# A change to a kernel

A Trainium2 kernel in raw Bass. Each change is traced through the code before it is run; then its result is given, and at the end why.

## The inputs

From the reference program:

~~~python
D_MODEL = 1024
BATCH = 1
SEQ = 1024
DEPTH = 2
N_MIXERS = 2
N_LRU_LAYERS = (DEPTH + N_MIXERS - 1) // N_MIXERS
N_RWKV_LAYERS = DEPTH // N_MIXERS
D_RNN = 1280
LRU_BLOCKS = 10
LRU_BLOCK = D_RNN // LRU_BLOCKS
CONV_WIDTH = 4
LRU_C = 8.0
LRU_MIN_RAD = 0.9
LRU_MAX_RAD = 0.999
RW_HEAD = 64
RW_HEADS = D_MODEL // RW_HEAD
LORA_DECAY = 64
LORA_AAA = 64
LORA_MV = 32
LORA_GATE = 160
N_SHIFT_MIX = 6
RW_GN_EPS = 64e-5
D_FF = ((8 * D_MODEL // 3 + 255) // 256) * 256
D_PLE = 256
RMS_EPS = 1e-6
_first_inputs = first_inputs
_narrow_inputs = first_inputs
DEPTH_2 = 1
CONV_WIDTH_2 = D_MODEL
CONV_SIZE = 31
SSM_WIDTH = D_MODEL // 2
SSM_GROUP = 16
SSM_GROUPS = SSM_WIDTH // SSM_GROUP
SSM_STATE = 64
DT_MIN = 0.001
DT_MAX = 0.1
LN_EPS = 1e-5
IN_SPLITS = (2 * CONV_WIDTH_2, CONV_WIDTH_2, SSM_WIDTH, SSM_WIDTH, D_MODEL, D_MODEL)
IN_WIDTH = sum(IN_SPLITS)
IN_OFFSETS = [int(v) for v in np.cumsum(IN_SPLITS)[:-1]]
_drawn_inputs = setup_inputs
def setup_inputs(seed=0):
    out = dict(first_inputs(seed))
    for name, value in second_inputs(seed + 1).items():
        if name != "x":
            out[name + "_2"] = value
    return out
def setup_inputs(seed=0):
    import zlib
    import numpy as np
    out = dict(_drawn_inputs(seed))
    spreads = {}
    factors = {'conv_b_2': 5.302,
     'conv_ln_gain_2': 3.648,
     'conv_ln_bias_2': 8.0,
     'ssm_lambda_re_2': 64.0,
     'ssm_lambda_im_2': 40.872,
     'ssm_log_dt_2': 44.208,
     'ssm_b_re_2': 57.296,
     'ssm_b_im_2': 58.672,
     'ssm_c_re_2': 58.928,
     'ssm_c_im_2': 56.64,
     'b_ssm_glu_2': 61.1,
     'post_norm_gain_2': 3.592}
    for name, (base, spread) in spreads.items():
        noise = np.random.default_rng([zlib.crc32(name.encode()), seed]).standard_normal(out[name].shape)
        drawn = base * np.exp(spread * noise) if base else spread * noise
        out[name] = jnp.asarray(drawn.astype(out[name].dtype))
    for name, factor in factors.items():
        out[name] = (out[name] * factor).astype(out[name].dtype)
    return out
~~~

## The kernel

This version passes the check below. Parts that the changes do not touch are left out, as marked.

~~~python
import numpy as np
import concourse.bass as bass
from concourse import mybir
from contextlib import ExitStack
P = 128
T = 1024
HALF = 512
D = 1024
DT = D // P
RNN = 1280
RT = RNN // P
FF = 2816
# ... lines 13 to 21 left out
CHUNK = 64
HEAD = 64
TAPS = 31
SSM_G, SSM_P, SSM_H = 32, 64, 16
SC = 8
SN = T // SC
SQ = SSM_G // 2
SU = SSM_G * SSM_H // P
# ... lines 30 to 48 left out
    def at(self, n):
        return self.base + n
    def passed(self, n):
        self.base += n
# ... lines 53 to 59 left out
def build(nc, A, out, stop=None, start=None):
    fp32, r32 = mybir.dt.float32, mybir.dt.float32r
# ... lines 62 to 64 left out
    with ctx:
# ... lines 66 to 93 left out
            def at(self, name, shape, dt, kib):
                return nc.alloc_sbuf_tensor_at(name, shape, dt, offset=self.base + int(kib * 1024))
# ... lines 96 to 121 left out
        decay8 = sb("ssm_decay8", [P, SQ])
        wraw, whi, wlo = [], [], []
        ps = [ctx.enter_context(nc.psum_tensor(f"ps{s}", [P, 2, HALF], fp32)) for s in "ABCD"]
        flat = [p[:, :, :].rearrange("p a b -> p (a b)") for p in ps]
        ident, mean = const[:, 0, :], const[:, 1, :]
        def after(name, n):
            s = sig(name)
            return s.sem, s.at(n)
        def tick(name, by=1):
            return sig(name).sem, by
        def passed(counts):
            for name, n in counts.items():
                sig(name).passed(n)
# ... lines 135 to 145 left out
        class Flow:
# ... lines 147 to 167 left out
            def extra(self, bank=None):
                if bank is None:
                    bank = self.next_bank
                    self.next_bank = (bank + 1) % 4
                self.bank_of.append(bank)
                self.nth.append(self.uses[bank])
                self.uses[bank] += 1
                return len(self.bank_of) - 1
# ... lines 176 to 211 left out
            def flat(self, turn):
                return flat[self.bank_of[turn]]
            def half(self, turn, h):
                return ps[self.bank_of[turn]][:, h, :]
            def free(self, turn):
                return after(f"ps_out_{self.bank_of[turn]}", self.nth[turn])
            def freed(self, turn):
                return after(f"ps_out_{self.bank_of[turn]}", self.nth[turn] + 1)
            def out(self, turn):
                return tick(f"ps_out_{self.bank_of[turn]}")
            def enter(self, pe, turn):
                if self.nth[turn] > 0:
                    pe.wait_ge(*self.free(turn))
            def begin(self, pe, n):
                pe.wait_ge(*after("w_lo", n + 1))
                self.enter(pe, self.turn_of[n])
            def product(self, pe, n, k, xh, xl, free=None):
                kt, t = self.strips[n][1], self.turn_of[n]
                for wp, xp in ((whi, xh), (whi, xl), (wlo, xh)):
                    for h in range(2):
                        mm = pe.matmul(self.half(t, h), wp[n % 3][:, k, :], xp[:, h * HALF:(h + 1) * HALF],
                                       start=(k == 0 and wp is whi and xp is xh), stop=(k == kt - 1 and wp is wlo))
                if k == kt - 1:
                    mm.then_inc(*tick("w_mm"))
                elif free is not None:
                    mm.then_inc(*tick(free))
            def whole(self, pe, n, xs, free=None):
                self.begin(pe, n)
                for k in range(self.strips[n][1]):
                    self.product(pe, n, k, *xs[k], free)
# ... lines 242 to 250 left out
            def passed(self):
                n, j = len(self.strips), len(self.loads)
                passed({"w_in_0": 16 * ((j + 1) // 2), "w_in_1": 16 * (j // 2), "w_hi": n, "w_lo": n, "w_mm": n})
                passed({f"ps_out_{a}": n for a, n in enumerate(self.uses)})
# ... lines 255 to 312 left out
        class Fast:
# ... lines 314 to 359 left out
            def product(self, pe, q, i, ready=None):
# ... lines 361 to 403 left out
            def passed(self):
                n = len(self.units)
                passed({f"q_in_{k}": 16 * n for k in range(4)})
                passed({"q_sum": 4 * n, "q_x": n, "q_p": n, "q_u": n, "q_c22": 2 * n, "q_7a": n})
# ... lines 408 to 497 left out
            def passed(self):
                passed({"n_sq": DT, "n_sum": DT - 1, "n_raw": 12, "n_t": 20, "n_hi": 22, "n_lo": 12, "n_late": 4,
                        "n_norm": 1, "n_rms": 1})
# ... lines 501 to 544 left out
            def passed(self):
                passed({"n_sq": DT, "n_sum": DT - 1, "n_raw": 12, "n_t": 16, "n_hi": 16, "n_lo": 12, "n_late": 4,
                        "n_norm": 1, "n_rms": 1})
        HX = dram("ffn_x", [len(FAST_GROUPS), 7, P, 4, HALF])
        class FastFeed:
# ... lines 550 to 585 left out
            def emit(self, block, tail, ahead=3):
# ... lines 587 to 652 left out
                def _(act):
                    def silu(q, z):
                        act.wait_ge(*after("q_g", 2 * q + z + 1))
                        act.activation(g[:, :, z, :], g[:, :, z, :], ACT.Silu).then_inc(*tick("q_silu"))
                    def stored(q):
# ... lines 658 to 874 left out
            def passed(self):
                n, out = self.inner, self.count - self.inner
                passed({"p_in": 16, "p_hi": 1, "p_lo": 1, "gate_act": DT, "ple_done": DT, "q_g": 2 * n, "q_silu": 2 * n,
                        "q_v": n, "q_h": 2 * n, "q_t": 4 * n, "hx_g": 32 * n, "hx_e": 16 * n, "hx_s": 16 * n,
                        "q_c11": out, "q_efree": out, "q_sfree": out, "x7_hi": 21, "x7_lo": 21})
                passed({f"x7_in_{i}": 48 for i in range(7)})
# ... lines 881 to 916 left out
            def passed(self):
                passed({"tail_sq": DT, "tail_sum": DT - 1, "tail_mean": 1, "tail_r": 1})
# ... lines 919 to 929 left out
        ROT_ = dram("ssm_rotd", [SU, P, 2 * 4 * SN])
# ... lines 931 to 933 left out
        class SsmPrepare:
# ... lines 935 to 976 left out
            def feed_through(self, pe, c):
                W, turn = self.W, self.gd_turn[c]
                cq = self.cq[:, :, :, :, :].rearrange("p z q i h -> p z q (i h)")
# ... lines 980 to 1020 left out
            def on_vector(self, dve):
                W, lam, bc, v, pw, pv, rp, bb, rot = self.W, self.lam, self.bc, self.v, self.pw, self.pv, self.rp, self.bb, self.rot
                self.chain = Chain(dve, sig("sp_chain"))
                ch = self.chain
# ... lines 1025 to 1091 left out
                def turned(a, b):
                    if a == 0:
                        ch(dve.tensor_copy(rp[:, 0, 0, :], V["cs"]))
                        ch(dve.tensor_copy(rp[:, 0, 1, :], V["sn"]))
                    for i in range(a, b):
                        cmul(rp[:, i + 1, 0, :], rp[:, i + 1, 1, :], rp[:, i, 0, :], rp[:, i, 1, :], rp[:, i, 0, :], rp[:, i, 1, :],
                             V["t"], V["t2"])
                def states_in(c):
# ... lines 1100 to 1105 left out
                    br, bi = (bb[:, z, at, :].unsqueeze(2).to_broadcast(dims) for z in range(2))
# ... lines 1107 to 1168 left out
            def passed(self):
                passed({"sp_in": 48, "sp_dt": 1, "sp_angle": 1, "sp_mag": 1, "sp_sin": 2, "sp_chain": self.chain.n, "sp_rot": 1})
                passed({n: SU for n in ("sp_va", "sp_bt_mm", "sp_cq", "sp_gd_mm", "sp_gd")})
                passed({n: 16 * SU for n in ("sp_bt_out", "sp_cq_out", "sp_rot_out", "sp_gd_out")})
                passed({"h_kept": 16 * DT})
# ... lines 1174 to 1180 left out
        class ScanRoom:
            def __init__(self, at):
# ... lines 1183 to 1198 left out
                early, late = at("sc_Gx", [P, 2, DT, CHUNK], fp32, 180.25), at("sc_Gy", [P, 2, DT, CHUNK], fp32, 168.25)
                self.Gx = [early[:, 0, :, :], early[:, 1, :, :], late[:, 0, :, :], late[:, 1, :, :]]
        class TimeMixIn:
# ... lines 1202 to 1323 left out
            def emit(self, block, last_read):
                W, xh, xl, tail, xs, at = self.W, self.xh, self.xl, self.tail, self.xs, self.at
                xn, mu1, qt, t, pre, stage = self.xn, self.mu1, self.qt, self.t, self.pre, self.stage
                at_lora, stored, prepare, scan = self.at_lora, self.stored, self.prepare, self.scan
# ... lines 1328 to 1639 left out
                def _(dve):
# ... lines 1641 to 1643 left out
                    def normed(k):
                        dve.scalar_tensor_tensor(out=xn[:, k, LEAD1:LEAD1 + T], in0=H[:, k, :], scalar=pcol("norm_mix1", k),
                                                 in1=root, op0=ALU.mult, op1=ALU.mult).then_inc(*tick("tm_x"))
# ... lines 1647 to 1778 left out
            def passed(self):
                n = len(self.stored)
                passed({f"tm_out_{s}": 16 * ((n - s + 2) // 3) for s in range(3)})
                passed({"tm_x": DT, "tm_hi": 4 * DT, "tm_lo": 4 * DT, "mx_t": 3 * DT, "mx_x": 3 * DT, "x_free": 3 * (DT - 1),
                        "lora_act": 3, "lora_pre": 3, "lora_hi": 3, "lora_lo": 3, "w_scaled": 6, "tm_lead": 1, "op_consts": 3, "mu1": 2,
                        "op_q": 4 * DT, "g_mm": 6, "g_low": 2})
                passed({n: DT for n in ("sa_mm", "op_sq", "op_ab", "op_s", "op_p", "op_pi", "op_pc", "op_k2", "op_rk", "op_n2", "op_rksum",
                                        "op_log", "op_root", "op_kk", "op_b")})
                passed({f"op_{n}_in_{z}": 16 * DT // 2 for n in "rv" for z in range(2)})
                passed({f"op_out_{n}_{z}": 16 * DT // 2 for n in ("rr", "ks", "aa", "ab", "vv") for z in range(2)})
                passed({"op_out_rr_0": 16})
        @stage
        def first_layer():
            PART = (5, 5)
            with ExitStack() as c:
# ... lines 1794 to 1858 left out
                tail = SquareSum(W, rms[:, 1, :], square[:, :])
# ... lines 1860 to 1873 left out
                with nc.Block() as block:
# ... lines 1875 to 2036 left out
                    def _(dve):
# ... lines 2038 to 2080 left out
                        def conv(n):
                            if n > 0:
                                dve.wait_ge(*after("conv", 4 * n))
                            dve.tensor_copy(rec[:, 0:3], col(9, n).to_broadcast([P, 3])).then_inc(*tick("rec_lead"))
# ... lines 2085 to 2167 left out
        def rwkv_scan(QD, pc, o, room):
# ... lines 2169 to 2181 left out
            def half(e):
                return slice(e * HEAD, (e + 1) * HEAD)
# ... lines 2184 to 2236 left out
            def place(key):
                return 4 + turn[key] % RING
            def used(t):
                return sum(incs[t % RING:t:RING])
            def enter(pe, key):
                t = turn[key]
                if t >= RING:
                    pe.wait_ge(*after(f"ring_{t % RING}", used(t)))
            def out(key):
                return tick(f"ring_{turn[key] % RING}")
# ... lines 2247 to 2249 left out
            with nc.Block() as block:
# ... lines 2251 to 2412 left out
                def _(act):
                    def w_out(w):
# ... lines 2415 to 2421 left out
                        act.activation(part(Wt[l][:, :, :], l, 0), part(eight[i % 2], l, 0), ACT.Copy).then_inc(*tick("sc_W"))
                    def to_xx(n):
# ... lines 2424 to 2426 left out
                        for e in range(2):
                            act.activation(XX[half(e), n % 4, 0, :, :], G[half(1 - e), n % 4, e, :, 0:CHUNK], ACT.Copy).then_inc(*tick("sc_raw"))
                    def to_gx(n):
# ... lines 2430 to 2433 left out
                        for e in range(2):
                            act.activation(Gx[n % 4][half(1 - e), :, :], G[half(1 - e), n % 4, e, :, 0:CHUNK], ACT.Copy).then_inc(*tick("sc_raw"))
                    def time_out(p, name, e, a):
                        dst = UV if name == "V" else BK
                        act.wait_ge(*after("pe_time", 3 * p + 1 + ("K", "B", "V").index(name)))
                        if p >= 2:
                            act.wait_ge(*(after("pe_y", 2 * p - 2) if name == "V" else after("pe_S", 2 * p - 3 + a)))
                        act.activation(dst[half(1 - e if name == "B" else e), (2 * p + a) % 4, e, :, :],
                                       eight[place(("time", p, name, e))][half(a), :, :], ACT.Copy).then_inc(*out(("time", p, name, e)))
                    def z_out(n):
# ... lines 2444 to 2446 left out
                        act.activation(Z[:, n % 2, :, :], eight[place(("Z", n))], ACT.Copy).then_inc(*out(("Z", n)))
# ... lines 2448 to 2451 left out
                    def y_out(n):
                        act.wait_ge(*after("pe_y", n + 1))
                        act.activation(o[:, :, n * CHUNK:(n + 1) * CHUNK], eight[place(("y", n))], ACT.Copy).then_inc(*out(("y", n)))
# ... lines 2455 to 2492 left out
                def _(pl):
# ... lines 2494 to 2496 left out
                    def begin(n):
                        x = XX[:, n % 4, 0, :, :]
                        pl.wait_ge(*after("sc_raw", 4 * n + 2))
                        pl.tensor_tensor(x, x, by_m(sfirst[:, :]), ALU.mult).then_inc(*tick("sc_first"))
                        pl.wait_ge(*after("sc_first", n + 1))
                        pl.tensor_tensor(x, x, by_m(seye[:, :]), ALU.add).then_inc(*tick("sc_eye_added"))
# ... lines 2503 to 2525 left out
                def _(dve):
# ... lines 2527 to 2542 left out
                    def turned(n):
                        dve.wait_ge(*after("sc_eye_added", n + 1))
                        turn_over(n, "sc_turned")
# ... lines 2546 to 2558 left out
                    def u_out(n):
                        dve.wait_ge(*after("pe_U", n + 1))
                        dve.tensor_copy(UV[half(0), n % 4, 1, :, :], eight[place(("U", n))][half(0), :, :]).then_inc(*out(("U", n)))
                    def state_out(n):
# ... lines 2563 to 2565 left out
                        dve.tensor_tensor(grown[:, :, :], eight[place(("S", n))], S[:, a, :, :], ALU.add).then_inc(*out(("S", n)))
# ... lines 2567 to 2595 left out
        class TimeMixOut:
# ... lines 2597 to 2604 left out
            def emit(self, block, Y, fast):
# ... lines 2606 to 2664 left out
                def _(act):
# ... lines 2666 to 2680 left out
                    def high(k):
                        act.wait_ge(*after("ro_gated", k + 1))
                        act.activation(self.hi[:, k, :], o[:, k, :], ACT.Copy).then_inc(*tick("ro_hi"))
# ... lines 2684 to 2768 left out
            def passed(self):
                passed({n: DT for n in ("ro_sum", "ro_sq", "ro_var", "ro_root", "ro_n", "ro_b", "ro_gated", "ro_hi", "ro_lo")})
                passed({f"ro_bn_in_{k}": 16 * ((DT - k + 2) // 3) for k in range(3)})
                passed({"h_back_a": 16 * 6, "h_back_b": 16 * 2})
# ... lines 2773 to 2821 left out
            def passed(self):
                passed({"tail_sq": 2 * DT, "tail_sum": 2 * DT - 2, "tail_mean": 2, "tail_r": 2, "tail_g2": 2, "tail_weight": 1})
        ZC, GC, GS, XD = (dram(f"hyd_{n}", [DT, P, T]) for n in ("zc", "gc", "gs", "x"))
        U_, ZS = (dram(f"hyd_{n}", [SU, P, T]) for n in ("u", "zs"))
        class HybridIn:
            LEAD = TAPS - 1
            AT_ONCE = 7
            def __init__(self, W, xh, xl, tail, room):
# ... lines 2830 to 2839 left out
                row = {"ca": 0, "cb": 8, "zc": 16, "u": 24, "zs": 28, "gc": 32, "gs": 40}
                self.at = []
                for j, (kind, i) in enumerate(self.order):
                    self.at.append(W.strip(A["hybrid_in"][row[kind] + i, :, :], DT))
                    if j == len(self.order) - 4:
# ... lines 2845 to 2850 stand in the diff
                W, order, at, number = self.W, self.order, self.at, self.number
# ... lines 2852 to 2857 stand in the diff
                func = {"zc": ACT.Silu, "u": ACT.Copy, "zs": ACT.Silu, "gc": ACT.Sigmoid, "gs": ACT.Sigmoid}
                @block.sync
                def _(sp):
                    W.load(sp, at[4])
                    for m in range(DT):
# ... lines 2863 to 2884 stand in the diff
                    W.begin(pe, at[0])
                    W.begin(pe, at[1])
                    for k in range(DT):
                        pe.wait_ge(*after("x12_lo", k + 1))
                        W.product(pe, at[0], k, *xs[k])
                        W.product(pe, at[1], k, *xs[k])
# ... lines 2891 to 2900 left out
                    for k in range(6, DT):
                        W.product(pe, at[-4], k, *xs[k])
                    W.whole(pe, at[-3], xs)
                    W.whole(pe, at[-2], xs)
                    W.enter(pe, self.var_turn)
                    pe.wait_ge(*after("ln_squares", DT - 1))
# ... lines 2907 to 2913 stand in the diff
                        act.wait_ge(*(after("ln_c", k + 1) if k < DT - 1 else W.freed(self.mean_turn)))
# ... lines 2915 to 2918 left out
                    tail.scalar_root(act, 0)
                    act.wait_ge(*after("w_mm", last_read + 1))
                    for m in range(DT):
                        act.wait_ge(*after("x12", m + 1))
                        act.activation(xh[:, m, :], tmp[m % 2], ACT.Copy).then_inc(*tick("x12_hi"))
                    tail.scalar_root(act, 1)
                    for key, n in zip(order, at):
# ... lines 2926 to 2932 left out
                        elif kind != "ca":
                            j = stored.index(key)
                            if j >= 4:
                                act.wait_ge(*after(f"hy_out_{j % 4}", 16 * (j // 4)))
                            act.activation(stage[:, j % 4, :], W.flat(t), func[kind]).then_inc(*W.out(t))
                            act.wait_ge(*W.freed(t))
                            act.dma_start(dst[kind][i, :, :], stage[:, j % 4, :]).then_inc(*tick(f"hy_out_{j % 4}", 16))
                        W.hi(act, n + 3)
                        if n == at[-4]:
# ... lines 2942 to 2951 stand in the diff
                def _(pl):
                    W.lo(pl, at[2])
                @block.vector
                def _(dve):
# ... lines 2956 to 3045 left out
                    dve.wait_ge(*after("ln_root", 1))
# ... lines 3047 to 3057 stand in the diff
        def second_layer():
            with ExitStack() as c:
# ... lines 3060 to 3080 left out
                ph, pl_ = at("ple1_ph", [P, PLE_T, T], r32, 72), at("ple1_pl", [P, PLE_T, T], r32, 80)
                square, sg = at("hy_square", [P, T], fp32, 88), at("hy_sg", [P, T], fp32, 92)
                st = at("hy_stage", [P, 4, T], fp32, 96)
                cu = at("hy_cu", [P, 2, TAPS - 1 + T], fp32, 120)
# ... lines 3085 to 3092 stand in the diff
                X = LateOperand(W, "norm_ffn1", fh, fl, fr, None, rms[:, 0, :], rms[:, 1, :])
                Z = Operand(W, 0, "norm_ple1", zh, zl, rms[:, 0, :], up[:, :], gate[:, :], rms[:, 1, :])
# ... lines 3095 to 3098 left out
                tail = Tail(W, (rms[:, 1, :], p[:, 0, :]), (square[:, :], p[:, 1, :]), weight[:, :])
# ... lines 3100 to 3112 left out
                tail.passed()
                W.passed()
                operands_passed(1)
        @stage
        def hybrid():
# ... lines 3118 to 3128 stand in the diff
                weight_ring(lambda name, shape, dt: at(name, shape, dt, ring_at[name]))
                g1 = at("hb_g", [P, T], fp32, 164)
                g = (rs[:, :], g1[:, :])
                zc = [t[:, j, :] for t in (sq, gg) for j in range(2)]
                ys, cs, ms = ([(h[:, k, :], l[:, k, :]) for k in range(n)] for h, l, n in ((yh, yl, SU), (ch, cl, DT), (mh, ml, DT)))
# ... lines 3134 to 3142 left out
                with nc.Block() as block:
                    tail = SsmTail(W, yh, rs[:, :])
                    ssm(block, at, rooms[2], y, tail)
                    @block.sync
                    def _(sp):
                        def load_zc(k):
                            if k == 0:
                                sp.wait_ge(*after("se", SU))
                            if k >= 4:
                                sp.wait_ge(*after("ln_y", k - 3))
                            sp.dma_start(zc[k % 4], ZC[k, :, :]).then_inc(*tick(f"zc_in_{k % 4}", 16))
                        def load_gg(j):
                            sp.wait_ge(*(W.freed(W.turn_of[(at_co + at_so)[j - 2]]) if j >= 2 else after("ln_y", DT + j - 1)))
# ... lines 3156 to 3166 left out
                        sp.wait_ge(*after("pe_yt", SU))
                        sp.dma_start(zs[:, :, :], ZS.rearrange("k p t -> p k t")).then_inc(*tick("zs_in", 16))
# ... lines 3169 to 3178 left out
                        for m in range(DT):
                            sp.wait_ge(*after("result", m + 1))
                            sp.dma_start(out[:, m, :], H[:, m, :]).then_inc(*tick("stored", 16))
                        sp.wait_ge(*after("stored", 16 * DT))
                    @block.tensor
                    def _(pe):
                        for m in range(0, SU, 2):
                            if m == 0:
# ... lines 3187 to 3189 left out
                                pe.wait_ge(*after("sy_t", SU - 1))
# ... lines 3191 to 3194 left out
                            else:
                                pe.wait_ge(*after("sy_t", SU))
# ... lines 3197 to 3222 left out
                    def _(act):
# ... lines 3224 to 3231 left out
                        def y_high(m):
                            act.wait_ge(*after("glu_z", m + 1))
                            act.wait_ge(*after("w_mm", at_glu[-1] + 1))
                            act.activation(yh[:, m, :], y[:, m, :], ACT.Copy).then_inc(*tick("y_hi"))
# ... lines 3236 to 3243 stand in the diff
                                W.hi(act, 4)
# ... lines 3245 to 3255 left out
                        for m in range(DT):
                            W.hi(act, at_so[m] + 2)
                            act.wait_ge(*after("co_added", m + 1))
                            act.activation(mh[:, m, :], H[:, m, :], ACT.Copy).then_inc(*tick("m_hi"))
# ... lines 3260 to 3274 left out
                    def _(pl):
                        W.lo(pl, 1)
                        pl.wait_ge(*after("pe_yc", SU))
                        W.lo(pl, at_wo[-1])
                    @block.vector
                    def _(dve):
                        def y_low(z, m):
                            dve.wait_ge(*after("y_hi", SU * z + m + 1))
                            dve.tensor_tensor(yl[:, m, :], y[:, m, :], yh[:, m, :].bitcast(fp32), ALU.subtract).then_inc(*tick("y_lo"))
# ... lines 3284 to 3287 left out
                        def c_low(k):
                            dve.wait_ge(*after("c_hi", k + 1))
# ... lines 3290 to 3297 stand in the diff
                        for k in range(4, DT):
# ... lines 3299 to 3303 left out
                        for m in range(SU):
# ... lines 3305 to 3307 left out
                            dve.tensor_tensor(y[:, m, :], y[:, m, :], zs[:, m, :], ALU.mult).then_inc(*tick("glu_z"))
# ... lines 3309 to 3337 left out
                        for m in range(DT + 1):
# ... lines 3339 to 3341 left out
                            if m > 0:
                                k = m - 1
                                dve.wait_ge(*after("post_n", k + 1))
                                dve.wait_ge(*after(f"x_in_{k}", 16))
# ... lines 3346 to 3352 stand in the diff
                passed({f"x_in_{m}": 16 for m in range(DT)})
# ... lines 3354 to 3356 left out
                passed({"gg_in_0": 128, "gg_in_1": 128, "zs_in": 16, "post_sum": DT - 1, "post_mean": 1, "post_root": 1,
                        "stored": 16 * DT, "y_hi": 2 * SU, "y_lo": 2 * SU, "glu_y": SU, "glu_z": SU})
        class SsmTail:
            def __init__(self, W, yh, root):
                self.W, self.yh, self.root = W, yh, root
            def normed(self, dve, k):
                dve.scalar_tensor_tensor(out=H[:, k, :], in0=H[:, k, :], scalar=pcol("ln_g2", k), in1=self.root,
                                         op0=ALU.mult, op1=ALU.mult).then_inc(*tick("ln_n"))
            def silu(self, act, k):
                if k >= 4:
                    act.wait_ge(*after("ln_n", k - 3))
                act.activation(H[:, k, :], H[:, k, :], ACT.Silu, bias=pcol("ln_b2", k)).then_inc(*tick("ln_act"))
            def high(self, act, m, y):
                act.wait_ge(*after("sy_t", m + 1))
                act.activation(self.yh[:, m, :], y[:, m, :], ACT.Copy).then_inc(*tick("y_hi"))
# ... lines 3372 to 3389 stand in the diff
            @block.sync
            def _(sp):
                def load_cq(k):
                    sp.dma_start(cq[k][:, :, :, :].rearrange("p z q n -> p (z q) n"),
                                 CQ_[k, :, :].rearrange("p (a n) -> p a n", n=HS + SSM_H)[:, :, SSM_H:]).then_inc(*tick(f"sq_in_{k}", 16))
# ... lines 3395 to 3402 left out
            def _(pl):
                pl.memset(toep[:, :, :], 0.0).then_inc(*tick("st_zero"))
# ... lines 3405 to 3432 stand in the diff
                    return ps[3 - k % 2][:, g % 2, (g // 2) * P:(g // 2 + 1) * P]
                def within(k):
# ... lines 3435 to 3445 stand in the diff
                    for g in range(8):
                        q, rows = g // 2, slice(64 * (g % 2), 64 * (g % 2) + 64)
                        for z in range(2):
                            mm = pe.matmul(place(k, g), ee[rows, k, z, q, 0:SN], cq[k][rows, z, q, :], start=False, stop=(g >= 6 and z == 1))
                    mm.then_inc(*tick("pe_yc"))
# ... lines 3451 to 3469 stand in the diff
                turned(2)
                chunks(3)
                turned(3)
                states(2)
# ... lines 3474 to 3485 left out
                back(3)
# ... lines 3487 to 3517 stand in the diff
                turned(2)
# ... lines 3519 to 3525 stand in the diff
                for k in range(SU):
                    if k > 0:
                        outputs(k)
                    act.wait_ge(*after("pe_yt", k + 1))
                    act.activation(y[:, k, :].rearrange("p (c i) -> p i c", i=SC), flat[k // (SU - 1)].rearrange("p (i c) -> p i c", i=SC),
                                   ACT.Gelu_apprx_tanh).then_inc(*tick("sy_t"))
                    tail.scalar(act, k, y)
            @block.vector
# ... lines 3534 to 3546 stand in the diff
                    two(t1, br, sin, ALU.mult)
                    two(xi, bi, cos, ALU.mult)
                    two(xi, xi, t1, ALU.subtract)
                    ch(dve.tensor_tensor_scan(out=flat2(br), data0=flat2(d0[:, :, :]), data1=flat2(xr),
# ... lines 3551 to 3553 left out
                    two(er, br, cos, ALU.mult)
                    two(t1, bi, sin, ALU.mult)
                    two(er, er, t1, ALU.subtract)
                    two(ei, br, sin, ALU.mult)
                    two(t1, bi, cos, ALU.mult)
# ... lines 3559 to 3572 stand in the diff
                group(3)
                chain_n.append(ch.n)
# ... lines 3575 to 3658 left out
~~~

## The check

Each version is built for the chip and then run in the instruction-level simulator with its race detector on. The run must end, and the outputs must be finite and agree with the reference within bounds. A version can fail by a data race, a semaphore race, a deadlock, NaN or inf, wrong values, a read of memory that it has not written, or a refusal by the build. The simulator fills memory that was never written with NaN and refuses most reads of bytes that still belong to an earlier tile. The race detector takes semaphore waits and drains, with what follows from them, as order. Queue order serves between TensorE's matmuls and transposes, except in the row-tile case below; on another engine it does not order a compute instruction's write after an earlier compute instruction's read, whatever the distance. It also counts as data races, when nothing orders them, two engines on one PSUM bank and 32-partition quadrant, reads included; two matmuls from different row tiles of one tiling mode into one bank and quadrant; and two Pool instructions in which different Q7 cores both read or both write the same 16 partitions, the cores being counted from each operand's start partition. A wait on an engine's compute instruction covers its earlier compute instructions. Most reads of SBUF or PSUM bytes last written under another tensor's name are refused, padding included.

## Change 1, to the kernel above

~~~diff
--- before.py
+++ after.py
@@ -2845,6 +2845,8 @@
                         self.mean_turn = W.extra()
                     if j == len(self.order) - 2:
                         self.var_turn = W.extra()
+                        self.chunk_turn = W.extra()
+                self.turned_turn, self.states_turn = W.extra(), W.extra()
                 self.number = {key: n for key, n in zip(self.order, self.at)}
                 self.stored = [key for key in self.order if key[0] not in ("ca", "cb")]
             def emit(self, block, last_read):
@@ -2852,6 +2854,7 @@
                 tail, xh, xl, tmp, stage, cu, odd, sg, gain = (self.tail, self.xh, self.xl, self.tmp, self.stage, self.cu,
                                                                 self.odd, self.sg, self.gain)
                 LEAD, stored = self.LEAD, self.stored
+                u, bt, rot, uc, ut0, b0, d0 = self.early
                 xs = [(xh[:, k, :], xl[:, k, :]) for k in range(DT)]
                 r12, r1 = tail.squares
                 dst = {"zc": ZC, "u": U_, "zs": ZS, "gc": GC, "gs": GS}
@@ -2863,22 +2866,22 @@
                         sp.wait_ge(*after("x_done", m + 1))
                         sp.dma_start(XD[m, :, :], H[:, m, :]).then_inc(*tick(f"x_out_{m}", 16))
                     W.load(sp, at[-1])
-                    u, bt, rot = self.early
                     sp.wait_ge(*after("x12_lo", DT))
                     for k in range(SU):
-                        sp.dma_start(rot[:, k, :, :, :].rearrange("p z q n -> p (z q n)"), ROT_[k, :, :]).then_inc(*tick("sr_in", 16))
+                        j = stored.index(("u", k))
+                        sp.wait_ge(*after(f"hy_out_{j % 4}", 16 * (j // 4 + 1)))
+                    for k in range(SU):
+                        sp.dma_start(u[:, k, :], U_[k, :, :]).then_inc(*tick(f"su_in_{k}", 16))
                     sp.wait_ge(*after("taps", (TAPS + 1) * DT))
                     for k in range(SU):
                         sp.dma_start(bt[:, k, :, :, :].rearrange("p z q n -> p (z q n)"), BT_[k, :, :]).then_inc(*tick("sb_in", 16))
-                    for k in range(SU):
-                        j = stored.index(("u", k))
-                        sp.wait_ge(*after(f"hy_out_{j % 4}", 16 * (j // 4 + 1)))
                     sp.wait_ge(*after("ln_var", 1))
                     for k in range(SU):
-                        sp.dma_start(u[:, k, :], U_[k, :, :]).then_inc(*tick("su_in", 16))
+                        sp.dma_start(rot[:, k, :, :, :].rearrange("p z q n -> p (z q n)"), ROT_[k, :, :]).then_inc(*tick("sr_in", 16))
                     sp.wait_ge(*after("sr_in", 16 * SU))
                     sp.wait_ge(*after("sb_in", 16 * SU))
-                    sp.wait_ge(*after("su_in", 16 * SU))
+                    for k in range(SU):
+                        sp.wait_ge(*after(f"su_in_{k}", 16))
                 @block.tensor
                 def _(pe):
                     tail.tensor(pe)
@@ -2907,7 +2910,33 @@
                     for h in range(2):
                         mm = pe.matmul(W.half(self.var_turn, h), mean, self.total[1][:, h * HALF:(h + 1) * HALF], start=True, stop=True)
                     mm.then_inc(*tick("ln_var"))
-                    W.whole(pe, at[-1], xs)
+                    W.enter(pe, self.chunk_turn)
+                    pe.wait_ge(*after("su_in_0", 16))
+                    for j in range(SC):
+                        mm = pe.transpose(W.half(self.chunk_turn, j // 4)[:, (j % 4) * P:(j % 4 + 1) * P], u[:, 0, j:T:SC], ident)
+                    mm.then_inc(*tick("first_uc"))
+                    W.begin(pe, at[-1])
+                    for k in range(5):
+                        W.product(pe, at[-1], k, *xs[k])
+                    W.enter(pe, self.turned_turn)
+                    pe.wait_ge(*W.freed(self.chunk_turn))
+                    for g in range(8):
+                        mm = pe.transpose(W.half(self.turned_turn, g // 4)[:, (g % 4) * P:(g % 4 + 1) * P],
+                                          uc[:, 0, g, :, :].rearrange("p j h -> p (j h)"), ident)
+                    mm.then_inc(*tick("first_ut"))
+                    W.product(pe, at[-1], 5, *xs[5])
+                    W.product(pe, at[-1], 6, *xs[6])
+                    W.enter(pe, self.states_turn)
+                    pe.wait_ge(*W.freed(self.turned_turn))
+                    pe.wait_ge(*after("sb_in", 16 * SU))
+                    for z in range(2):
+                        for q in range(4):
+                            for g in range(2):
+                                mm = pe.matmul(W.half(self.states_turn, z)[g * 64:(g + 1) * 64, q * SN:(q + 1) * SN],
+                                               bt[:, 0, z, q, g * 64:(g + 1) * 64], ut0[:, 2 * q + g, :],
+                                               start=True, stop=True, tile_position=(0, g * 64))
+                    mm.then_inc(*tick("first_b"))
+                    W.product(pe, at[-1], 7, *xs[7])
                 @block.scalar
                 def _(act):
                     def square(k):
@@ -2942,10 +2971,20 @@
                             for m in range(DT):
                                 square(m)
                         if n == at[-2]:
+                            act.wait_ge(*after("first_uc", 1))
+                            act.activation(uc[:, 0, :, :, :].rearrange("p g j h -> p j g h"),
+                                           W.flat(self.chunk_turn).rearrange("p (j g h) -> p j g h", j=SC, g=8), ACT.Copy)\
+                               .then_inc(*W.out(self.chunk_turn))
                             act.wait_ge(*after("ln_var", 1))
                             act.activation(self.root, W.flat(self.var_turn), ACT.Ln, bias=eps[:, 2:3]).then_inc(*W.out(self.var_turn))
                             act.wait_ge(*W.freed(self.var_turn))
                             act.activation(self.root, self.root, ACT.Exp, scale=-0.5).then_inc(*tick("ln_root"))
+                            act.wait_ge(*after("first_ut", 1))
+                            act.activation(ut0[:, :, :].rearrange("p g c -> p (g c)"), W.flat(self.turned_turn), ACT.Copy)\
+                               .then_inc(*W.out(self.turned_turn))
+                            act.wait_ge(*after("first_b", 1))
+                            act.activation(b0[:, :, :, :].rearrange("p z q c -> p (z q c)"), W.flat(self.states_turn), ACT.Copy)\
+                               .then_inc(*W.out(self.states_turn))
                     for s in range(4):
                         act.wait_ge(*after(f"hy_out_{s}", 4 * len(stored)))
                 @block.gpsimd
@@ -3047,11 +3086,15 @@
                     for m in range(4):
                         dve.scalar_tensor_tensor(out=H[:, m, :], in0=H[:, m, :], scalar=pcol("ln_g2", m), in1=self.root,
                                                  op0=ALU.mult, op1=ALU.mult).then_inc(*tick("ln_n"))
+                    dve.tensor_copy(d0[:, :, :], decay8[:, 0:4].unsqueeze(2).to_broadcast([P, 4, SN])).then_inc(*tick("first_d0"))
+                    dve.wait_ge(*after("first_d0", 1))
+                    dve.memset(d0[:, :, 0:1], 0.0).then_inc(*tick("first_d0"))
             def passed(self):
                 passed({"x12": DT, "x12_hi": DT, "x12_lo": DT, "x_done": DT, "gain": 1, "cu_lead": 1,
                         "taps": (TAPS + 1) * DT, "ln_total": DT - 1, "ln_mean": 1, "ln_c": DT - 1, "ln_sq": DT,
                         "ln_squares": DT - 1, "ln_var": 1, "ln_root": 1, "ln_n": 4})
-                passed({"sr_in": 16 * SU, "sb_in": 16 * SU, "su_in": 16 * SU})
+                passed({"sr_in": 16 * SU, "sb_in": 16 * SU, "first_uc": 1, "first_ut": 1, "first_b": 1, "first_d0": 2})
+                passed({f"su_in_{k}": 16 for k in range(SU)})
                 passed({f"x_out_{m}": 16 for m in range(DT)})
                 passed({f"hy_out_{s}": 4 * len(self.stored) for s in range(4)})
         @stage
@@ -3085,8 +3128,10 @@
                 odd = at("hy_odd", [P, T], fp32, 129)
                 total, root = at("hy_total", [P, 2, T], fp32, 72), at("hy_root", [P, T], fp32, 160)
                 squares = at("hy_squares", [P, 2, T], fp32, 80)
-                early = (at("ssm_u", [P, SU, T], fp32, 72), at("ssm_bt", [P, SU, 2, 4, P], fp32, 120),
-                         at("ssm_rot", [P, SU, 2, 4, SN], fp32, 168))
+                early = (at("ssm_u", [P, SU, T], fp32, 168), at("ssm_bt", [P, SU, 2, 4, P], fp32, 120),
+                         at("ssm_rot", [P, SU, 2, 4, SN], fp32, 72), at("ssm_uc", [P, 2, 8, SC, SSM_H], fp32, 64),
+                         at("ssm_ut0", [P, 8, SN], fp32, 88), at("ssm_b0", [P, 2, 4, SN], fp32, 92),
+                         at("ssm_d0", [P, 4, SN], fp32, 184))
                 rooms[1:] = [root, early]
                 gain, weight = at("hy_gain", [P, DT], fp32, 184), at("tail_weight", [P, DT], fp32, 184.5)
                 W = Flow()
@@ -3118,11 +3163,11 @@
             with ExitStack() as c:
                 at = Arena("arena2", 186, c).at
                 rs, y = rooms[1], at("ssm_y", [P, SU, T], fp32, 4)
-                yh, yl = at("hb_yh", [P, SU, T], r32, 120), at("hb_yl", [P, SU, T], r32, 168)
-                zs = at("hb_zs", [P, SU, T], fp32, 72)
+                yh, yl = at("hb_yh", [P, SU, T], r32, 120), at("hb_yl", [P, SU, T], r32, 72)
+                zs = at("hb_zs", [P, SU, T], fp32, 168)
                 sq, gg = at("hb_sq", [P, 2, T], fp32, 20), at("hb_gg", [P, 2, T], fp32, 28)
                 ch, cl = mh, ml = at("hb_ch", [P, DT, T], r32, 36), at("hb_cl", [P, DT, T], r32, 88)
-                xa, xb = at("hb_xa", [P, SU, T], fp32, 4), at("hb_xb", [P, SU, T], fp32, 72)
+                xa, xb = at("hb_xa", [P, SU, T], fp32, 4), at("hb_xb", [P, SU, T], fp32, 168)
                 x = [(xa if m < SU else xb)[:, m % SU, :] for m in range(DT)]
                 ring_at = {"whi2C": 0, "wlo2C": 68, "wlo2A": 136, "wlo2B": 140,
                            "wraw2A": 144, "wraw2B": 148, "whi2A": 152, "whi2B": 156}
@@ -3236,8 +3281,8 @@
                         def c_high(k):
                             act.wait_ge(*after("ln_y", k + 1))
                             act.activation(ch[:, k, :], H[:, k, :], ACT.Copy).then_inc(*tick("c_hi"))
-                        tail.silu(act, 6)
-                        tail.silu(act, 7)
+                        for k in range(4, DT):
+                            tail.silu(act, k)
                         for k in range(DT):
                             c_high(k)
                             if k == 2:
@@ -3290,8 +3335,8 @@
                             dve.tensor_tensor(cl[:, k, :], H[:, k, :], ch[:, k, :].bitcast(fp32), ALU.subtract).then_inc(*tick("c_lo"))
                         for m in range(SU - 1):
                             y_low(0, m)
-                        tail.normed(dve, 6)
-                        tail.normed(dve, 7)
+                        for k in range(4, DT):
+                            tail.normed(dve, k)
                         for k in range(4):
                             c_gated(k)
                         y_low(0, SU - 1)
@@ -3346,7 +3391,8 @@
                                 dve.tensor_tensor(H[:, k, :], H[:, k, :], x[k], ALU.add).then_inc(*tick("result"))
                 passed({"st_zero": 1, "st_in": 16 * SC, "dve_chain": chain_n.pop()})
                 passed({"ln_n": DT - 4})
-                passed({n: SU for n in ("pe_uc", "su_c", "pe_ut", "su_t", "pe_b", "sb_b", "se", "pe_yc", "pe_yt", "sy_t")})
+                passed({n: SU - 1 for n in ("pe_uc", "su_c", "pe_ut", "su_t", "pe_b", "sb_b")})
+                passed({n: SU for n in ("se", "pe_yc", "pe_yt", "sy_t")})
                 passed({"sy_c": 2 * SU})
                 passed({f"{n}_in_{k}": 16 for n in ("sq",) for k in range(SU)})
                 W.passed()
@@ -3372,18 +3418,18 @@
             def scalar(self, act, k, y):
                 if k == 0:
                     self.W.hi(act, 1)
-                if k == 1:
+                if k == 2:
                     self.W.hi(act, 2)
                 self.high(act, k, y)
         def ssm(block, at, early, y, tail):
             HS = SC * SSM_H
-            u, bt, rot = early
-            b, d0 = at("ssm_b", [P, 2, 2, 4, SN], fp32, 20), at("ssm_d0", [P, 4, SN], fp32, 28)
-            tm = at("ssm_tm", [P, 3, 4, SN], fp32, 30)
-            toep, ut = at("ssm_toep", [P, SSM_G, HS], fp32, 36), at("ssm_ut", [P, SSM_G, SN], fp32, 52)
-            ee = at("ssm_e", [P, SU, 2, 4, SN + 1], fp32, 88)
-            cq = [at(f"ssm_cq{k}", [P, 2, 4, HS], fp32, kib) for k, kib in enumerate((104.125, 108.125, 112.125, 68))]
-            uc = at("ssm_uc", [P, 2, 8, SC, SSM_H], fp32, 136)
+            u, bt, rot, uc, ut0, b0, d0 = early
+            b = b0, at("ssm_b1", [P, 2, 4, SN], fp32, 20)
+            tm = at("ssm_tm", [P, 3, 4, SN], fp32, 28)
+            toep = at("ssm_toep", [P, SSM_G, HS], fp32, 36)
+            ut = [ut0] + [at(f"ssm_ut{k}", [P, 8, SN], fp32, 48 + 4 * k) for k in range(1, SU)]
+            ee = at("ssm_e", [P, SU, 2, 4, SN + 1], fp32, 96)
+            cq = [at(f"ssm_cq{k}", [P, 2, 4, HS], fp32, kib) for k, kib in enumerate((112.125, 24, 0, 164))]
             yc = u[:, :, :].rearrange("p k t -> p (k t)").rearrange("p (k i g h) -> p k i g h", k=SU, i=SC, g=8)
             def flat2(t):
                 return t.rearrange("p a b -> p (a b)")
@@ -3405,28 +3451,28 @@
             @block.tensor
             def _(pe):
                 def chunks(k):
-                    if k >= 1:
-                        pe.wait_ge(*after("su_c", k))
+                    if k >= 2:
+                        pe.wait_ge(*after("su_c", k - 1))
                     for j in range(SC):
                         mm = pe.transpose(ps[0][:, j // 4, (j % 4) * P:(j % 4 + 1) * P], u[:, k, j:T:SC], ident)
                     mm.then_inc(*tick("pe_uc"))
                 def turned(k):
-                    pe.wait_ge(*after("su_c", k + 1))
-                    if k >= 1:
-                        pe.wait_ge(*after("su_t", k))
+                    pe.wait_ge(*after("su_c", k))
+                    if k >= 2:
+                        pe.wait_ge(*after("su_t", k - 1))
                     for g in range(8):
                         mm = pe.transpose(ps[1][:, g // 4, (g % 4) * P:(g % 4 + 1) * P],
                                           uc[:, k % 2, g, :, :].rearrange("p j h -> p (j h)"), ident)
                     mm.then_inc(*tick("pe_ut"))
                 def states(k):
-                    pe.wait_ge(*after("su_t", k + 1))
-                    if k >= 1:
-                        pe.wait_ge(*after("sb_b", k))
+                    pe.wait_ge(*after("su_t", k))
+                    if k >= 2:
+                        pe.wait_ge(*after("sb_b", k - 1))
                     for z in range(2):
                         for q in range(4):
                             for g in range(2):
                                 mm = pe.matmul(ps[2][g * 64:(g + 1) * 64, z, q * SN:(q + 1) * SN],
-                                               bt[:, k, z, q, g * 64:(g + 1) * 64], ut[:, 8 * k + 2 * q + g, :],
+                                               bt[:, k, z, q, g * 64:(g + 1) * 64], ut[k][:, 2 * q + g, :],
                                                start=True, stop=True, tile_position=(0, g * 64))
                     mm.then_inc(*tick("pe_b"))
                 def place(k, g):
@@ -3435,11 +3481,11 @@
                     if k == 0:
                         pe.wait_ge(*after("st_in", 16 * SC))
                     elif k == 1:
-                        pe.wait_ge(*after("sb_b", SU))
+                        pe.wait_ge(*after("sb_b", SU - 1))
                     else:
                         pe.wait_ge(*after("sy_c", 2 * k - 2))
                     for g in range(8):
-                        pe.matmul(place(k, g), ut[:, 8 * k + g, :], toep[:, 8 * k + g, :], start=(g < 2), stop=False)
+                        pe.matmul(place(k, g), ut[k][:, g, :], toep[:, 8 * k + g, :], start=(g < 2), stop=False)
                 def carried(k):
                     pe.wait_ge(*after("se", k + 1))
                     pe.wait_ge(*after(f"sq_in_{k}", 16))
@@ -3451,19 +3497,16 @@
                 def back(k):
                     pe.wait_ge(*after("sy_c", 2 * k + 2))
                     if k == 0:
-                        pe.wait_ge(*after("su_c", SU))
+                        pe.wait_ge(*after("su_c", SU - 1))
                     elif k < SU - 1:
                         pe.wait_ge(*after("sy_t", k))
                     else:
-                        pe.wait_ge(*after("su_t", SU))
+                        pe.wait_ge(*after("su_t", SU - 1))
                     for i in range(SC):
                         mm = pe.transpose(ps[k // (SU - 1)][:, i // 4, (i % 4) * P:(i % 4 + 1) * P],
                                           yc[:, k, i, :, :].rearrange("p g h -> p (g h)"), ident)
                     mm.then_inc(*tick("pe_yt"))
-                chunks(0)
-                turned(0)
                 chunks(1)
-                states(0)
                 turned(1)
                 chunks(2)
                 states(1)
@@ -3487,31 +3530,28 @@
             @block.scalar
             def _(act):
                 def turned(k):
-                    act.wait_ge(*after("pe_ut", k + 1))
-                    act.activation(ut[:, 8 * k:8 * k + 8, :].rearrange("p g c -> p (g c)"), flat[1], ACT.Copy).then_inc(*tick("su_t"))
+                    act.wait_ge(*after("pe_ut", k))
+                    act.activation(ut[k][:, :, :].rearrange("p g c -> p (g c)"), flat[1], ACT.Copy).then_inc(*tick("su_t"))
                 def states(k):
-                    act.wait_ge(*after("pe_b", k + 1))
+                    act.wait_ge(*after("pe_b", k))
                     if k >= 2:
                         act.wait_ge(*after("se", k - 1))
-                    act.activation(b[:, k % 2, :, :, :].rearrange("p z q c -> p (z q c)"), flat[2], ACT.Copy).then_inc(*tick("sb_b"))
+                    act.activation(b[k % 2][:, :, :, :].rearrange("p z q c -> p (z q c)"), flat[2], ACT.Copy).then_inc(*tick("sb_b"))
                 def chunks(k):
-                    act.wait_ge(*after("pe_uc", k + 1))
-                    if k >= 2:
-                        act.wait_ge(*after("pe_ut", k - 1))
+                    act.wait_ge(*after("pe_uc", k))
+                    if k >= 3:
+                        act.wait_ge(*after("pe_ut", k - 2))
                     act.activation(uc[:, k % 2, :, :, :].rearrange("p g j h -> p j g h"),
                                    flat[0].rearrange("p (j g h) -> p j g h", j=SC, g=8), ACT.Copy).then_inc(*tick("su_c"))
                 def outputs(k):
                     act.wait_ge(*after("pe_yc", k + 1))
                     if k == 0:
-                        act.wait_ge(*after("pe_uc", SU))
+                        act.wait_ge(*after("pe_uc", SU - 1))
                     for e in range(2):
                         act.activation(yc[:, k, :, e:8:2, :].rearrange("p i q h -> p q i h"),
                                        ps[3 - k % 2][:, e, :].rearrange("p (q i h) -> p q i h", q=4, i=SC), ACT.Copy)\
                            .then_inc(*tick("sy_c"))
-                chunks(0)
-                turned(0)
                 chunks(1)
-                states(0)
                 turned(1)
                 chunks(2)
                 states(1)
@@ -3519,7 +3559,7 @@
                 chunks(3)
                 turned(3)
                 states(2)
-                for k in range(6):
+                for k in range(4):
                     tail.silu(act, k)
                 outputs(0)
                 states(3)
@@ -3534,13 +3574,14 @@
             def _(dve):
                 ch = Chain(dve, sig("dve_chain"))
                 def turns(k):
-                    br, bi = b[:, k % 2, 0, :, :], b[:, k % 2, 1, :, :]
+                    br, bi = b[k % 2][:, 0, :, :], b[k % 2][:, 1, :, :]
                     cos, sin = rot[:, k, 0, :, :], rot[:, k, 1, :, :]
                     er, ei = (ee[:, k, z, :, 1:] for z in range(2))
                     t1, xr, xi = (tm[:, i, :, :] for i in range(3))
                     def two(o, a, p, op):
                         ch(dve.tensor_tensor(o, a, p, op))
-                    dve.wait_ge(*after("sb_b", k + 1))
+                    if k >= 1:
+                        dve.wait_ge(*after("sb_b", k))
                     two(t1, bi, sin, ALU.mult)
                     two(xr, br, cos, ALU.mult)
                     two(xr, xr, t1, ALU.add)
@@ -3559,14 +3600,10 @@
                     dve.tensor_tensor(ei, ei, t1, ALU.add).then_inc(*tick("se"))
                     dve.wait_ge(*after("se", k + 1))
                 ch(dve.memset(ee[:, :, :, :, 0:1], 0.0))
-                ch(dve.tensor_copy(d0[:, :, :], decay8[:, 0:4].unsqueeze(2).to_broadcast([P, 4, SN])))
-                ch(dve.memset(d0[:, :, 0:1], 0.0))
                 def group(k):
                     if k > 0:
                         ch(dve.tensor_copy(d0[:, :, 1:], decay8[:, 4 * k:4 * k + 4].unsqueeze(2).to_broadcast([P, 4, SN - 1])))
                     turns(k)
-                for k in range(4, 6):
-                    tail.normed(dve, k)
                 group(0)
                 group(1)
                 group(2)
~~~

### Trace

1. Hunks in order.
- HybridIn gets three PSUM turns: `chunk_turn`, `turned_turn`, `states_turn`.
- `early` grows to seven tensors. SP loads u first (`su_in_k`), then bt, then rot.
- PE runs chunk 0's transposes and state product around strip `at[-1]`. Act copies uc, ut0, b0. DVE builds d0.
- Addresses in KiB: u 168, bt 120, rot 72, uc 64, ut0 88, b0 92, d0 184. In hybrid: yl 72, zs and xb 168.
- The silu and normed split moves from 6/7 to 4..7. `pe_uc` and its peers count 3. `W.hi(act, 2)` moves to k == 2.
- ssm rooms: b1 20, tm 28, toep 36, ut1..3 at 52/56/60, ee 96, cq at 112.125/24/0/164.

2. PSUM turns. `extra` rotates four two-bank tensors. Call `at[-4]`'s tensor b. Then mean is b+1, `at[-3]` b+2, `at[-2]` b+3, var b, chunk b+1, `at[-1]` b+2, turned b+3, states b. Each `enter` waits the previous user's copy: mean, `at[-2]`, var. The open accumulation in b+2 is not touched by turned (b+3) or states (b), so splitting the strip after k=4 and k=6 does not disturb its has_written bits. Product 7 still increments `w_mm`.

3. Could PE and Act wait on each other? Act after `at[-2]`: first_uc, ln_var, first_ut, first_b. PE issues var, chunk, products 0..4, turned (waits uc copied), products 5 and 6, states (waits ut0 copied and sb_in 64), product 7. SP needs x12_lo, stored u strips and taps, all from earlier work. No cycle is visible. The copy of `at[-1]` comes after first_b on Act, and product 7 follows first_b on PE. This closes.

4. Legality of the state matmul: K=128, M=64, N=128, tile_position (0, g*64), output partitions g*64. The two column tiles write different quadrants in one row tile. ut0 and b0 hold 1024 fp32 per partition, matching the flat source.

5. Old contents in the second layer. u at 168 uses the bytes rot had after x12_lo, with a stronger wait. rot at 72..88 uses the bytes u had after ln_var. ut0 and b0 replace square and sg. Act writes b0 after first_b, which follows sb_in, hence taps, and the printed names give sg no use after gating. ut0 follows PE's x12_lo waits. d0 at 184..186 covers gain and weight. DVE writes it after ln_root, which follows ln_var and ln_squares, later than the taps. What lies at 64..72 in this arena is left out.

6. d0: the copy ticks 1, DVE waits 1, the memset ticks 2, and passed is 2. The next block reads it. The scheme already relies on block order, since silu(0) takes H with no wait.

7. ssm counts. chunks(1), (2), (3) give pe_uc 1, 2, 3. Act chunks(3) overwrites uc[1] after pe_ut 1, which is turned(1). chunks(2) overwrites uc[0], whose reader was in the previous block. Act states(2) writes b0 after se 1, and states(3) writes b1 after se 2. turns(k) waits sb_b k. within(1) takes ps[2] after sb_b 3. back(0) waits su_c 3. All agree with the three-unit passed counts.

8. silu and normed. Act runs silu 0..3, later 4..7 with ln_n 1..4. DVE's y_low 0..2 need y_hi only, then normed gives ln_n 4. rs is overwritten only after the GLU products, which need y_low 3, issued after normed. No cycle and no race.

9. Space in hybrid, in bytes where near. ee is 4·2·4·129·4 = 16512 bytes, 96 to 112.125. cq0 is 112.125 to 116.125, below bt at 120. tm is 28 to 34, toep 36 to 52, ut1..3 52 to 64, uc 64 to 72. Within ssm nothing overlaps.

10. The scan rooms against later tenants. cq2 at 0..4 lies under whi2C. hi(2) now follows outputs(2), which waits pe_yc 3, and that covers carried(2). cq3 at 164 lies under g1, whose use belongs to the GLU stage after pe_yc 4. uc[1] at 68 lies under wlo2C, and lo(2) needs hi(2), which Act issues after its turned(3) waited on pe_ut. cq0, ut0, b0 and ee lie under cl, written after c_hi, which follows pe_yc 4 on Act.

11. cq1 at 24..28. `sq` is at 20..28 and `zc = [t[:, j, :] for t in (sq, gg) ...]`, so zc[1] is exactly 24..28. The load is `sp.dma_start(zc[k % 4], ZC[k, :, :])`. For k=0 SP waits `after("se", SU)`, and k=1 adds no wait. The reader of cq1 is PE's carried(1), `cq[k][rows, z, q, :]`, completing at pe_yc 2. Does se 4 imply pe_yc 2?

12. se 4 comes from DVE turns(3), which waits sb_b 3 and its own chain. sb_b 3 comes from Act's states(3), after outputs(0), which of pe_yc waits only for 1. PE's within(1) itself waits `after("sb_b", SU - 1)`, that is 3. So carried(1) starts after sb_b 3, in parallel with turns(3), and DVE waits nothing from PE after that. se 4 therefore does not cover the read of cq1. DVE runs group(2) then group(3) with no PE wait between them.

13. Before the change 20..36 held b, d0 and tm, so se 4 closed every access that it needed to: all last reads were DVE's. Now one tenant is read by PE. PE would usually finish first in time, but the detector needs an order. The Trainium skill's DMA page says that a semaphore wait happens on the issuing sequencer before dispatch, so only SP's waits can supply it. SP lines 3156 to 3166 are left out. A weight load there that waits on a later w_hi could cover pe_yt 1 and perhaps carried(1). No printed line does.

14. yl at 72 over rot: DVE's own reads are closed by the waits on se. zs and xb at 168 over u/yc wait pe_yt SU, as zs did at 72.

15. Weighing. The new work in the first block, its turns and its counts close. The one access without a printed order is the DMA of zc[1] into cq1's bytes against PE's carried(1), guarded only by se 4. Hidden SP waits might cover it. The forecast is a data race between that DMA write and the PE read.

Verdict before the run: it fails with a data race (chance of passing: 42 in 100).

### Result

The version failed with a data race.

~~~text
RaceCondition: Single-core race (core 0)
WRITE(hb_sq_30788) without proper synchronization with prior op READ(ssm_cq1_30812) which is PE instruction #17597, but this WRITE is only synchronized with PE instructions through #17596. The current op is SDMA packets on HWDGE queue of SP (qSPDynamicHW) engines 0,1,2,3,4,5,6,7,8,9,10,11,12,13,14,15 (#546 on engine 0).
Prior Instruction I-30991 :  PE Matmult wait:S[signal32]>=346 out=[dt.float32@psC_set:[[1024, 128], [1, 128]]] in=[dt.float32@ssm_cq1_30812_set:[[1024, 64], [1, 128]], dt.float32@ssm_e_30810_set+1032:[[4128, 64], [1, 128]]] start_tensor_calc=False stop_tensor_calc=False tile_size=(64, 128) tile_position=(0, 0) 
Current Instruction I-31286 :  SP DMACopy out=[dt.float32@hb_sq_30788_set+1024:[[2048, 128], [1, 1024]]] in=[dt.float32@hyd_zc_set+131072:[[1024, 128], [1, 1024]]] queue=qSPDynamicHW mode=Copy oob_is_err=True cce_op=AluOpType.bypass single_packet=False ant_dge_precooked=True  update:S[signal71]+=16
~~~

## Trying a fix

Steps 11 to 13 found it. I-31286 writes `hb_sq` at +1024, fed from `hyd_zc` +131072: `zc[1]`. I-30991 reads `ssm_cq1` with `ssm_e` at +1032: `carried(1)`'s first product, #17597. `load_zc(1)` can wait for `pe_yc` 2.

~~~diff
--- before.py
+++ after.py
@@ -3194,4 +3194,6 @@
                             if k == 0:
                                 sp.wait_ge(*after("se", SU))
+                            if k == 1:
+                                sp.wait_ge(*after("pe_yc", 2))
                             if k >= 4:
                                 sp.wait_ge(*after("ln_y", k - 3))
~~~

`pe_yc` 2 is ticked by the last product of `carried(1)`, so every read of cq1 precedes the write. No count changes. `carried(1)` needs `se` 2, `sq_in_1` and earlier PE work, none of it likely to follow `load_zc(1)` on SP, so a deadlock is unlikely. The other `zc` slots lie over b1 and tm, whose last readers are DVE's and closed by `se` 4. A later race, hidden by this one, is the main risk. Chance of passing: 83 in 100.

The patched version passed the check.

The run confirms that the added wait closes the race and brings no deadlock; the patched version was not run on a chip. It cures the fault and keeps the whole change. It gives up the overlap of the `zc[1]` load, and of SP work queued behind it, with `carried(1)`. That nothing `carried(1)` needs follows the load rested on left-out lines. By the printed lines, a wait for `pe_yc` 2 in DVE's `turns(3)`, before its tick of `se`, would also give the order, but that form was not run and part of PE's order is left out.

## Why change 1 failed

A count covers a reader on another engine only if the wait chain passes through that reader or a later instruction of its engine; this is the detector's rule on waits. The Trainium skill's TensorE page says that matmuls complete in program order, so the last product's increment covers all of `carried(1)`. Before the change these bytes held half of `b`, last read by DVE.

On a chip the overwrite is equally unordered: a late PE would read ZC data in place of `cq1`, the moving operand of `carried(1)`. Whether timing exposes it is not run.

The trace in hindsight. The forecast was right, by the right cause. Steps 11 and 12 decided it, and they hold.

The result settles the doubt in steps 13 and 15: no left-out SP wait covers `carried(1)`. The patched version shows that the other overlays, turns and waits of steps 2 to 10 and 14 satisfy the check. Step 5 on KiB 64 to 72 and on `sg`, and step 8 on when `rs` is overwritten, rested on left-out lines.

To carry over. When a buffer moves to bytes that a later DMA or engine refills, check that the refill's waits cover the new tenant's last access on each engine that uses it; here a DVE count guarded bytes that PE now reads.
